# A change to a kernel

A Trainium2 kernel in Tile. Each change is traced through the code before it is run; then its result is given, and at the end why.

## The inputs

From the reference program:

~~~python
D_MODEL = 1024
BATCH = 1
SEQ = 256
DEPTH = 2
DEC_BATCH = 8
DEC_SEQ = 4
PAST_LEN = 2048
PAGE_SIZE = 128
CONV_CH = D_MODEL // 2
CONV_K = 31
RET_HEADS = 4
RET_DK = (D_MODEL // 2) // RET_HEADS
RET_DV = RET_DK
RET_QK = RET_HEADS * RET_DK
RET_WIDTH = RET_HEADS * RET_DV
MIX_WIDTH = CONV_CH + RET_WIDTH
MIX_IN = 2 * CONV_CH + 2 * RET_QK + 2 * RET_WIDTH
RET_CHUNK = 128
ROPE_BASE = 10000.0
D_FF = 4 * D_MODEL
N_MEM = 256
CA_HEADS = 4
CA_HEAD_DIM = D_MODEL // CA_HEADS
EPS = 1e-6
GN_EPS = 1e-5
kernel_name = "hymba_conformer_retnet_decoder_step"
F32 = jnp.float32
_drawn_inputs = setup_inputs
def setup_inputs(seed: int = 0) -> dict:
    key = jax.random.key(seed)
    ks = iter(jax.random.split(key, 40))
    def nrm(shape, scale):
        return jax.random.normal(next(ks), shape, F32) * scale
    def gain(shape):
        return 1.0 + 0.05 * jax.random.normal(next(ks), shape, F32)
    return {
        "x_prompt": nrm((BATCH, SEQ, D_MODEL), 1.0),
        "x_sample": nrm((DEC_BATCH, DEC_SEQ, D_MODEL), 1.0),
        "state_conv": nrm((DEPTH, DEC_BATCH, CONV_K - 1, CONV_CH), 0.5),
        "state_ret": nrm((DEPTH, DEC_BATCH, RET_HEADS, RET_DK, RET_DV), 0.3),
        "cache_mem_k": nrm((DEPTH, DEC_BATCH, N_MEM, CA_HEADS, CA_HEAD_DIM), 1.0),
        "cache_mem_v": nrm((DEPTH, DEC_BATCH, N_MEM, CA_HEADS, CA_HEAD_DIM), 1.0),
        "mem_prompt": nrm((BATCH, N_MEM, D_MODEL), 1.0),
        "g_ffn1": gain((DEPTH, D_MODEL)),
        "w1_ffn1": nrm((DEPTH, D_MODEL, D_FF), D_MODEL ** -0.5),
        "w3_ffn1": nrm((DEPTH, D_MODEL, D_FF), D_MODEL ** -0.5),
        "w2_ffn1": nrm((DEPTH, D_FF, D_MODEL), D_FF ** -0.5),
        "g_mix": gain((DEPTH, D_MODEL)),
        "w_in": nrm((DEPTH, D_MODEL, MIX_IN), D_MODEL ** -0.5),
        "conv_w": nrm((DEPTH, CONV_K, CONV_CH), CONV_K ** -0.5),
        "conv_b": nrm((DEPTH, CONV_CH), 0.02),
        "conv_ln_g": gain((DEPTH, CONV_CH)),
        "conv_ln_b": nrm((DEPTH, CONV_CH), 0.02),
        "ret_gn_g": gain((DEPTH, RET_HEADS, RET_DV)),
        "w_out": nrm((DEPTH, MIX_WIDTH, D_MODEL), MIX_WIDTH ** -0.5),
        "g_ca": gain((DEPTH, D_MODEL)),
        "g_mem": gain((DEPTH, D_MODEL)),
        "w_cq": nrm((DEPTH, D_MODEL, D_MODEL), D_MODEL ** -0.5),
        "w_ck": nrm((DEPTH, D_MODEL, D_MODEL), D_MODEL ** -0.5),
        "w_cv": nrm((DEPTH, D_MODEL, D_MODEL), D_MODEL ** -0.5),
        "w_co": nrm((DEPTH, D_MODEL, D_MODEL), D_MODEL ** -0.5),
        "g_ffn2": gain((DEPTH, D_MODEL)),
        "w1_ffn2": nrm((DEPTH, D_MODEL, D_FF), D_MODEL ** -0.5),
        "w3_ffn2": nrm((DEPTH, D_MODEL, D_FF), D_MODEL ** -0.5),
        "w2_ffn2": nrm((DEPTH, D_FF, D_MODEL), D_FF ** -0.5),
        "g_final": gain((D_MODEL,)),
    }
def setup_inputs(seed=0):
    import zlib
    import numpy as np
    out = dict(_drawn_inputs(seed))
    spreads = {}
    factors = {'conv_ln_b': 5.187, 'g_ca': 8.0}
    for name, (base, spread) in spreads.items():
        noise = np.random.default_rng([zlib.crc32(name.encode()), seed]).standard_normal(out[name].shape)
        drawn = base * np.exp(spread * noise) if base else spread * noise
        out[name] = __import__('jax').numpy.asarray(drawn.astype(out[name].dtype))
    for name, factor in factors.items():
        out[name] = (out[name] * factor).astype(out[name].dtype)
    return out
~~~

## The kernel

This version passes the check below. Parts that the changes do not touch are left out, as marked.

~~~python
from contextlib import ExitStack
import numpy as np
import concourse.bass as bass
import concourse.tile as tile
from concourse import mybir
from concourse._compat import with_exitstack
F32 = mybir.dt.float32
F32R = mybir.dt.float32r
AF = mybir.ActivationFunctionType
ALU = mybir.AluOpType
AX = mybir.AxisListType
PSUM = bass.MemoryType.PSUM
PASSES = [(e, u, w) for e in range(2) for u, w in ((0, 0), (1, 0), (0, 1))]
L = 2
NP = 256
NS = 32
NT = NP + NS
NB = 8
PAST = 2048
EPS = 1e-6
GN_EPS = 1e-5
CONV_K = 31
CA_SCALE = 256.0 ** -0.5
V_FFN1, V_MIX, V_CA, V_MEM, V_FFN2 = 0, 8, 16, 24, 32
V_CW, V_CB, V_LG, V_LB, V_GN = 40, 164, 168, 172, 176
NV = 180
WARM = 10
def _log_gamma():
    return np.log1p(-np.exp2(-5.0 - np.arange(4, dtype=np.float32))).astype(np.float32)
def _constants():
# ... lines 31 to 33 left out
    pos = np.concatenate(
        [np.arange(NP, dtype=np.float32), np.tile(PAST + np.arange(4, dtype=np.float32), NB)]
# ... lines 36 to 59 left out
    bmask = np.tile(b[:, None] == np.arange(NB)[None], (4, 1))
# ... lines 61 to 64 left out
    at, o = {}, 0
    for k, v in parts.items():
        at[k] = (o, v.shape[1])
# ... lines 68 to 70 left out
def trunk_kernel(ctx: ExitStack, tc: tile.TileContext, d, o, cat):
    nc = tc.nc
    V, S, P, G = nc.vector, nc.scalar, nc.tensor, nc.gpsimd
    gamma4 = [float(np.float32(np.exp(4.0 * float(g)))) for g in _log_gamma()]
    def pool(name, bufs, **kw):
        return ctx.enter_context(tc.tile_pool(name=name, bufs=bufs, **kw))
    const = pool("const", 1)
    xp = pool("xp", 1)
    rawp = pool("rawp", 5)
# ... lines 80 to 88 left out
    def page(shape, dt=F32):
        t = pgp.tile(shape, dt, tag="pg", name="pg")
        return t
    def tmp(shape=(128, NT), dt=F32):
        t = tmpp.tile(list(shape), dt, tag="tmp", name="tmp")
        return t
    def small(n):
        t = smallp.tile([128, n], F32, tag="small", name="small")
        return t
    def mm_bank():
        t = psm.tile([128, 512], F32, tag="mm", name="mm")
        return t
    def sm_bank():
        t = pss.tile([128, 512], F32, tag="sm", name="sm")
        return t
    def conv_bank():
        t = psc.tile([128, 512], F32, tag="cv", name="cv")
        return t
    def later(n):
        return tc.high_priority(offset=-n)
    def sooner(n):
        return tc.high_priority(offset=n)
    def tt(out, a, b, op):
        return V.tensor_tensor(out=out, in0=a, in1=b, op=op)
    def act(out, in_, func=AF.Copy, **kw):
        return S.activation(out=out, in_=in_, func=func, **kw)
    ncst = sum(w for _, w in cat.values())
    cst = const.tile([128, ncst], F32, name="cst")
    vec = const.tile([128, L * NV + 8], F32, name="vec")
    ones = const.tile([128, 128], F32, name="ones")
    epst = const.tile([128, 1], F32, name="epst")
    def C(name, a=0, n=None, rows=slice(0, 128)):
        off, w = cat[name]
        return cst[rows, off + a:off + (w if n is None else a + n)]
    def vcol(l, base, k):
        i = l * NV + base + k
        return vec[:, i:i + 1]
    def ident(n=128):
        return C("ident", 0, n, slice(0, n))
    tiles = []
    first = {}
    TAP_LATER = 500
    for l in range(L):
        for name, src, kind in (
            [("w13a", d["w13"][2 * l], "split"), ("w2a", d["w2"][2 * l], "split"),
             ("win", d["win"][l], "pool"), ("wck", d["wsq"][l, 1], "pool"),
             ("wcv", d["wsq"][l, 2], "split"), ("wout", d["wsq"][l, 0], "split"),
             ("wcq", d["wsq"][l, 3], "split"), ("wco", d["wsq"][l, 4, 0:1], "split"),
             ("vv", d["vv"][l], "raw"), ("wco1", d["wsq"][l, 4, 1:4], "split"),
             ("w13b", d["w13"][2 * l + 1], "split"), ("w2b", d["w2"][2 * l + 1], "split")]
        ):
            first[l, name] = len(tiles)
            for i in range(src.shape[0]):
                tiles.append((src[i], kind))
    NTL = len(tiles)
    raw, his, los = {}, {}, {}
    splits = [i for i, t in enumerate(tiles) if t[1] != "raw"]
    state = dict(load=0, hi=0, lo=0)
    raw_done = set()
    split_done = set()
    def pump(max_split=NTL):
        moved = True
        while moved:
            moved = False
            j = state["load"]
            if j < NTL and (j < 5 or (j - 5) in raw_done):
                t = rawp.tile([128, 2048], F32, tag="raw", name="raw")
                for sl in HEAD if j == 0 else pieces(1):
                    nc.sync.dma_start(out=t[:, sl], in_=tiles[j][0][:, sl])
                    if j == 0 and sl.start:
                        load_x(nc.sync)
                raw[j] = t
                if j == 2:
                    nc.sync.dma_start(out=vec, in_=d["vec"])
                if j == 6:
                    memt.extend(mem_load(p, nc.sync) for p in range(2))
                if j == 8:
                    nc.sync.dma_start(out=cst, in_=d["cst_tab"])
                state["load"] += 1
                moved = True
            n = state["hi"]
            if n < min(len(splits), max_split) and splits[n] in raw and (n < 3 or splits[n - 3] in split_done):
                t = hip.tile([128, 2048], F32R, tag="hi", name="hi")
                for sl in HEAD if n == 0 else pieces(4 if n == 1 else 2):
                    hi_ins[n] = act(t[:, sl], raw[splits[n]][:, sl])
                his[splits[n]] = t
                state["hi"] += 1
                moved = True
            n = state["lo"]
            if n < state["hi"] and (n < 2 or splits[n - 2] in split_done):
                i = splits[n]
                t = lop.tile([128, 2048], F32R, tag="lo", name="lo")
                on_pool = tiles[i][1] == "pool"
                for sl in HEAD if n == 0 else pieces(4 if on_pool or n == 1 else 2):
                    lo_ins[n] = (G if on_pool else V).tensor_tensor(
                        out=t[:, sl], in0=raw[i][:, sl], in1=his[i].bitcast(F32)[:, sl],
                        op=ALU.subtract)
                los[i] = t
                raw_done.add(i)
                raw.pop(i)
                state["lo"] += 1
                moved = True
    HEAD = [slice(0, 256), slice(256, 768), slice(768, 1280), slice(1280, 2048)]
    hi_ins, lo_ins = {}, {}
    def pieces(n):
        w = 2048 // n
        return [slice(w * q, w * q + w) for q in range(n)]
    def retire(i):
        if tiles[i][1] != "raw":
            split_done.add(i)
            his.pop(i)
            los.pop(i)
        else:
            raw_done.add(i)
            raw.pop(i)
        pump()
    def mm_pass(ps, w, i, col, k, x, start, stop):
        sl = slice(k * 256 + col * 128, k * 256 + col * 128 + 128)
        P.matmul(ps, lhsT=w[i][:, sl], rhs=x[k // 4][:, k % 4, :], start=start, stop=stop)
    def mm3(ps, i, col, k, xh, xl, start, stop):
        mm_pass(ps, his, i, col, k, xh, start, False)
        mm_pass(ps, los, i, col, k, xh, False, False)
        mm_pass(ps, his, i, col, k, xl, False, stop)
    proj_banks = []
    def proj(i, xh, xl, late=0, outer=False, spare=False, mid=None):
        pa, pb = (sm_bank(), sm_bank()) if spare else (mm_bank(), mm_bank())
        proj_banks[:] = [pa, pb]
        ps = (pa[:, :NT], pb[:, :NT])
        n = 8 - late
        order = ([(c, q) for q in range(n) for c in range(2)] if outer
                 else [(c, q) for c in range(2) for q in range(n)])
        for col, q in order:
            if mid and (col, q) == (0, 6):
                mid()
            mm3(ps[col], i, col, q, xh, xl, q == 0, q == 7)
        for q in range(n, 8):
            for col in range(2):
                mm_pass(ps[col], his, i, col, q, xh, False, False)
                mm_pass(ps[col], los, i, col, q, xh, False, False)
        for col in range(2):
            for q in range(n, 8):
                mm_pass(ps[col], his, i, col, q, xl, False, q == 7)
        return ps
    def rsqrt_from(ps, scale, n=NT, out=None):
        y, t = tmp(), tmp()
        act(y[:, :n], ps, AF.Abs_reciprocal_sqrt, scale=scale)
        tt(t[:, :n], y[:, :n], y[:, :n], ALU.mult)
        V.scalar_tensor_tensor(out=t[:, :n], in0=ps, scalar=-0.5 * scale, in1=t[:, :n],
                               op0=ALU.mult, op1=ALU.mult)
        V.scalar_tensor_tensor(out=out, in0=t[:, :n], scalar=1.5, in1=y[:, :n],
                               op0=ALU.add, op1=ALU.mult)
    def norm_scale(xh, xl, k, g):
        hi, lo = xh[k // 4][:, k % 4, :], xl[k // 4][:, k % 4, :]
        act(hi, X[:, k, :], AF.Copy, scale=g)
        V.scalar_tensor_tensor(out=lo, in0=X[:, k, :], scalar=g, in1=hi.bitcast(F32),
                               op0=ALU.mult, op1=ALU.subtract)
    def norm_chunk(xh, xl, acc, k, g):
        norm_scale(xh, xl, k, g)
        square_chunk(acc, X[:, k, :], k)
    def square_chunk(acc, src, k, n=NT):
        if isinstance(acc, list) and k == 7:
            t = tmp()
            act(t[:, :n], src, AF.Square)
            acc.append(t)
            return
        if isinstance(acc, list):
            acc = acc[0]
        if k == 0:
            act(acc[:, :n], src, AF.Square)
            return
        t = tmp()
        act(t[:, :n], src, AF.Square)
        return add_square(acc[:, :n], t[:, :n], k, 1024)
    def add_square(acc, t, k, width):
        if k == 1:
            V.scalar_tensor_tensor(out=acc, in0=acc, scalar=EPS * width / 128, in1=t,
                                   op0=ALU.add, op1=ALU.add)
        else:
            return tt(acc, acc, t, ALU.add)
    def new_rs():
        t = rsp.tile([128, NT], F32, tag="rs", name="rs", bufs=2)
        return t
    def rms_finish(acc, n=NT, out=None):
        b = sm_bank()
        P.matmul(b[:, :n], lhsT=ones, rhs=acc[:, :n], start=True, stop=True)
        rs = out if out is not None else new_rs()
        rsqrt_from(b[:, :n], 1.0 / 1024, n, rs[:, :n])
        return rs
    def new_xg():
        return [page([128, 4, NT], F32R) for _ in range(2)], [page([128, 4, NT], F32R) for _ in range(2)]
    def new_acc():
        t = rsp.tile([128, NT], F32, tag="acc", name="acc", bufs=2)
        return t
    def mem_load(p, q):
        t = page([128, 4, NP])
        q.dma_start(out=t, in_=d["memT"][:, 4 * p:4 * p + 4, :])
        return t
    memt = []
    def mem_squares():
        macc = new_acc()
        for kk in range(8):
            square_chunk(macc, memt[kk // 4][:, kk % 4, :], kk, NP)
        memt[:] = [macc]
    def ffn(l, which, xh, xl, acc, nxt):
        i0 = first[l, "w13" + which]
        gh, gl = [], []
        rs = None
        lead = l == 0 and which == "a"
        def gated(f, ps):
            t1, t3 = tmp(), tmp()
            tt(t1, ps[0], rs, ALU.mult)
            act(t1, t1, AF.Silu)
            out = tt(t3, ps[1], rs, ALU.mult)
            if lead and f == 2:
                with tc.issue_after(held[1].ins):
                    retire(i0 + f)
            elif not lead or f > 2:
                retire(i0 + f)
            if f % 4 == 0:
                gh.append(page([128, 4, NT], F32R))
                gl.append(page([128, 4, NT], F32R))
            tt(t3, t3, t1, ALU.mult)
            hi, lo = gh[-1][:, f % 4, :], gl[-1][:, f % 4, :]
            act(hi, t3)
            tt(lo, t3, hi.bitcast(F32), ALU.subtract)
            return out
        held, got = [], []
        for f in range(32):
            i = i0 + f
            early = lead and f == 2
            ps = proj(i, xh, xl, late=2 if f == 0 else 0, outer=f == 0 or lead and f == 1, spare=early,
                      mid=(lambda: got.append(rms_finish(acc))) if early else None)
            if lead and f < 2:
                held.append(ps)
                if f == 0:
                    retire(i)
                    with tc.issue_after(hi_ins[2].ins), tc.issue_after(lo_ins[2].ins), sooner(400):
                        for k in range(8):
                            tail = square_chunk(acc, X[:, k, :], k)
                        act(small(1), epst, AF.Abs_reciprocal_sqrt)
                else:
                    with tc.issue_after(tail.ins):
                        retire(i)
                continue
            if f == 0:
                rs = rms_finish(acc)
            if early:
                rs = got[0]
                for e in range(2):
                    held[e] = gated(e, held[e])
            if lead:
                if f == 8:
                    mem_squares()
                if f == 10:
                    macc = memt.pop()
                    rms_finish(macc, NP, mrs)
                    b = sm_bank()
                    for mc in range(2):
                        P.matmul(b[:, mc:mc + 1], lhsT=macc[:, 128 * mc:128 * mc + 128],
                                 rhs=ones[:, 0:1], start=True, stop=True)
                    rsqrt_from(b[:, 0:2], 1.0 / 1024, 2, mrt)
            gated(f, ps)
        i0 = first[l, "w2" + which]
        nh, nl = (None, None) if nxt is None else new_xg()
        nacc = new_acc() if nxt is not None else [new_acc()]
        for c in range(4):
            pa, pb = mm_bank(), mm_bank()
            ps = (pa[:, :NT], pb[:, :NT])
            for r in range(4):
                i = i0 + 4 * c + r
                for col in range(2):
                    for k in range(8):
                        mm3(ps[col], i, col, k, gh[2 * r:2 * r + 2], gl[2 * r:2 * r + 2],
                            r == 0 and k == 0, r == 3 and k == 7)
                if r < 3:
                    retire(i)
            for col in range(2):
                k = 2 * c + col
                V.scalar_tensor_tensor(out=X[:, k, :], in0=ps[col], scalar=0.5, in1=X[:, k, :],
                                       op0=ALU.mult, op1=ALU.add)
                if nxt is None:
                    square_chunk(nacc, X[:, k, :], k)
                    act(X[:, k, :], X[:, k, :], AF.Copy, scale=vec[:, L * NV + k:L * NV + k + 1])
                else:
                    norm_chunk(nh, nl, nacc, k, nxt(k))
            retire(i)
            if nxt is None and c == 2:
                act(small(1), X[:, 5, 0:1], AF.Abs_reciprocal_sqrt)
        return nh, nl, nacc
    def mixing(l, xh, xl, acc):
# ... lines 379 to 386 left out
        O = page([128, 8, 128])
        st = {}
        def glu(c, ps):
            t, g = ps[0], tmp()
            tt(g, ps[1], st["rs"], ALU.mult)
            act(g, g, AF.Sigmoid)
            tt(t, t, st["rs"], ALU.mult)
            tt(uP[:, c, 30:286], t[:, :NP], g[:, :NP], ALU.mult)
            tt(uS[:, c, :, 30:34], t[:, NP:].rearrange("p (b l) -> p b l", b=NB),
               g[:, NP:].rearrange("p (b l) -> p b l", b=NB), ALU.mult)
        def conv_sample(c, bank):
            w = bank[:, NT:NT + 32]
            act(w[:, 0:CONV_K], vec[:, l * NV + V_CW + 31 * c:l * NV + V_CW + 31 * c + CONV_K])
            pr = page([128, NB, 4, CONV_K])
            u = uS[:, c, :, 0:4]
            win = bass.AP(u.tensor, u.offset, [u.ap[0], (34, NB), (1, 4), (1, CONV_K)])
            wb = bass.AP(w.tensor, w.offset, [w.ap[0], (0, NB), (0, 4), (1, CONV_K)])
            tt(pr, wb, win, ALU.mult)
            ys = y[:, c, NP:NT]
            V.tensor_reduce(out=ys.rearrange("p (b l) -> p b l", b=NB), in_=pr, axis=AX.X, op=ALU.add)
# ... lines 407 to 430 left out
        def rot(ps, dst):
            b = sm_bank()[:, :NT]
            act(b[0:64, :], ps[64:128, :])
            act(b[64:128, :], ps[0:64, :])
            tt(dst, ps, st["cr"], ALU.mult)
            tt(b, b, st["sr"], ALU.mult)
            tt(dst, b, dst, ALU.add)
        def qk(h, ps):
            q, k = tmp(), tmp()
            rot(ps[0], q)
            rot(ps[1], k)
            act(ksam[:, h, :], k[:, NP:])
            act(qsam[:, h, :], q[:, NP:])
            G.tensor_tensor(out=qdz[:, h, :].rearrange("p (b s) -> p b s", s=36)[:, :, 0:4],
                            in0=q[:, NP:].rearrange("p (b l) -> p b l", l=4),
                            in1=C("qds", 32 * h, 32).rearrange("p (b l) -> p b l", l=4), op=ALU.mult)
            kq[h] = (q, k)
        def vg(h, ps):
            v, g = tmp(), tmp()
            tt(v, ps[0], st["rs"], ALU.mult)
            tt(g, ps[1], st["rs"], ALU.mult)
            act(sg[:, h, :], g, AF.Silu)
            act(vsam[:, h, :], v[:, NP:])
            vh[h] = v
        def rA(h):
            q, k = kq.pop(h)
            tp, sc = sm_bank(), sm_bank()
# ... lines 458 to 467 left out
            rp[h] = pg
        def rB(h):
            v = vh.pop(h)
            tp = sm_bank()
            for c in range(2):
                sl = slice(128 * c, 128 * c + 128)
                P.transpose(tp[:, sl], v[:, sl], ident())
            act(rp[h][:, 256:512], tp[:, 0:256])
        def rC(h):
            pg = rp.pop(h)
            ob = sm_bank()
# ... lines 479 to 490 left out
        bs = rsp.tile([128, 9, 6], F32, tag="bs", name="bs")
        mv9 = rsp.tile([128, 9, 2], F32, tag="mv9", name="mv9")
        def rS0():
            stk = st["stk"] = page([128, 2, 4, 96], F32R)
            ks = tmp([128, 4, NS])
            G.tensor_tensor(out=ks, in0=ksam, in1=C("kds").rearrange("p (h t) -> p h t", h=4), op=ALU.mult)
            for n, src in enumerate((ks, vsam)):
                hi = stk[:, n, :, 0:32]
                act(hi, src)
                act(stk[:, n, :, 64:96] if n else stk[:, n, :, 32:64], src)
                G.tensor_tensor(out=stk[:, n, :, 32:64] if n else stk[:, n, :, 64:96], in0=src,
                                in1=hi.bitcast(F32), op=ALU.subtract)
# ... lines 503 to 525 left out
        def rS2():
# ... lines 527 to 536 left out
            OS = tmp([128, 128])
# ... lines 538 to 540 left out
        def rS3(e):
            for h in range(4):
                b = sm_bank()
                for n in range(2):
                    P.matmul(b[:, 256 * n:256 * n + 256], lhsT=st["kt"][:, 128 * h:128 * h + 128],
                             rhs=st["ve"][2 * e + n][0:96, :, h, :], start=True, stop=True)
                t = s0[h][:, 4 * e:4 * e + 4, :].rearrange("p b v -> p (b v)")
                V.scalar_tensor_tensor(out=t, in0=t, scalar=gamma4[h], in1=b,
                                       op0=ALU.mult, op1=ALU.add)
                if e == 1:
                    G.dma_start(out=o["rets"][l, h], in_=s0[h])
        def gn():
# ... lines 553 to 565 left out
            for n in range(9):
                t = O[:, n, :] if n < 8 else st["OS"]
                act(t, t, AF.Identity, scale=r[:, n:n + 1], bias=nm[:, n:n + 1])
        mh, ml = [None] * 2, [None] * 2
        def gate():
            mh[1], ml[1] = page([128, 4, NT], F32R), page([128, 4, NT], F32R)
            sb = sm_bank()
            P.transpose(sb[:, 0:128], st["OS"], ident())
            for e in range(2):
                b = sm_bank()
                for n in range(4):
                    P.transpose(b[:, 128 * n:128 * n + 128], O[:, 4 * e + n, :], ident())
                for h in (2 * e, 2 * e + 1):
                    t = sg[:, h, :]
                    V.scalar_tensor_tensor(out=t[:, :NP], in0=b[:, 256 * (h % 2):256 * (h % 2) + 256],
                                           scalar=vcol(l, V_GN, h), in1=t[:, :NP],
                                           op0=ALU.mult, op1=ALU.mult)
                    V.scalar_tensor_tensor(out=t[:, NP:], in0=sb[:, 32 * h:32 * h + 32],
                                           scalar=vcol(l, V_GN, h), in1=t[:, NP:],
                                           op0=ALU.mult, op1=ALU.mult)
                    act(mh[1][:, h, :], t)
                    tt(ml[1][:, h, :], t, mh[1][:, h, :].bitcast(F32), ALU.subtract)
        def c1():
            b = sm_bank()
            for c in range(4):
                act(y[:, c, NP:], y[:, c, NP:], AF.Identity, bias=vcol(l, V_CB, c))
            ya, yb = tmp(), tmp()
            tt(ya, y[:, 0, :], y[:, 1, :], ALU.add)
            tt(yb, y[:, 2, :], y[:, 3, :], ALU.add)
            tt(ya, ya, yb, ALU.add)
            P.matmul(b[:, :NT], lhsT=ones, rhs=ya, start=True, stop=True)
            mu = tmp()
            act(mu, b[:, :NT], AF.Copy, scale=1.0 / 512)
            for c in range(4):
                tt(y[:, c, :], y[:, c, :], mu, ALU.subtract)
                t = tmp()
                act(t, y[:, c, :], AF.Square)
                if c:
                    add_square(sq, t, c, 512)
                else:
                    sq = t
            st["sq"] = sq
        def c2():
            b = sm_bank()
            P.matmul(b[:, :NT], lhsT=ones, rhs=st["sq"], start=True, stop=True)
            r = tmp()
            rsqrt_from(b[:, :NT], 1.0 / 512, NT, r)
            mh[0], ml[0] = page([128, 4, NT], F32R), page([128, 4, NT], F32R)
            for c in range(4):
                t = y[:, c, :]
                tt(t, t, r, ALU.mult)
                act(t, t, AF.Silu, scale=vcol(l, V_LG, c), bias=vcol(l, V_LB, c))
                V.tensor_copy(out=mh[0][:, c, :], in_=t)
                tt(ml[0][:, c, :], t, mh[0][:, c, :].bitcast(F32), ALU.subtract)
        mn = [None] * 4
        def mem(p):
            st["mem", p] = mem_load(p, nc.scalar)
        def memn(p):
            t = st.pop(("mem", p))
            for kk in range(4 * p, 4 * p + 4):
                if kk % 2 == 0:
                    mn[kk // 2] = page([128, 2, 2, NP], F32R)
                g, src = vcol(l, V_MEM, kk), t[:, kk - 4 * p, :]
                hi, lo = mn[kk // 2][:, kk % 2, 0, :], mn[kk // 2][:, kk % 2, 1, :]
                act(hi, src, AF.Copy, scale=g)
                V.scalar_tensor_tensor(out=lo, in0=src, scalar=g, in1=hi.bitcast(F32),
                                       op0=ALU.mult, op1=ALU.subtract)
        mk, mv, cvb = [None] * 2, [None] * 2, [None] * 2
        def ck_tile(n):
            i = first[l, "wck"] + n
            if n % 2 == 0:
                mk[n // 2] = page([128, 4, NP])
            for col in range(2):
                b = mm_bank()
                for kk in range(8):
                    sl = slice(kk * 256 + col * 128, kk * 256 + col * 128 + 128)
                    m = mn[kk // 2][:, kk % 2]
                    P.matmul(b[:, :NP], lhsT=his[i][:, sl], rhs=m[:, 0, :], start=kk == 0, stop=False)
                    P.matmul(b[:, :NP], lhsT=his[i][:, sl], rhs=m[:, 1, :], start=False, stop=False)
                    P.matmul(b[:, :NP], lhsT=los[i][:, sl], rhs=m[:, 0, :], start=False, stop=kk == 7)
                c = 2 * n + col
                tt(mk[c // 4][:, c % 4, :], b[:, :NP], mrs, ALU.mult)
            retire(i)
            if n % 2:
                G.dma_start(out=o["memk"][l, n // 2], in_=mk[n // 2])
        def cv_tile(n):
            i, cb = first[l, "wcv"] + n, n // 2
            for mc in range(2):
# ... lines 654 to 658 left out
                for e in range(4):
                    kk, sl = 4 * (n % 2) + e, slice(e * 512, e * 512 + 512)
                    mh_, ml_ = (mn[kk // 2][:, kk % 2, u, 128 * mc:128 * mc + 128] for u in range(2))
                    P.matmul(b, lhsT=mh_, rhs=his[i][:, sl], start=kk == 0, stop=False)
                    P.matmul(b, lhsT=ml_, rhs=his[i][:, sl], start=False, stop=False)
                    P.matmul(b, lhsT=mh_, rhs=los[i][:, sl], start=False, stop=kk == 7)
                if n % 2:
                    act(mv[mc][:, 512 * cb:512 * cb + 512], b, AF.Copy, scale=mrt[:, mc:mc + 1])
# ... lines 667 to 669 left out
                    G.dma_start(out=o["memv"][l, 128 * mc:128 * mc + 128, :], in_=mv[mc])
        def load_s0():
            for h in range(4):
                t = page([128, NB, 128])
                G.dma_start(out=t, in_=d["s0"][l, h])
                s0.append(t)
        def u_out():
            G.dma_start(out=o["convp"][l], in_=uP[:, :, 256:286])
            for c in range(4):
                G.dma_start(out=o["convs"][l, :, c], in_=uS[:, c, :, 4:34])
        def at(f, *a):
            return lambda: f(*a)
        steps = {
            4: [u_out], 5: [at(mem, 0), at(mem, 1)], 6: [at(rA, 0)], 7: [at(rB, 0)],
            8: [at(rC, 0), at(rA, 1)], 9: [at(rB, 1), at(memn, 0)], 10: [at(rC, 1), at(rA, 2), at(memn, 1)],
            11: [rS0, at(rB, 2), load_s0], 12: [at(rC, 2), at(rA, 3)], 13: [at(rB, 3), rS1],
            14: [at(rC, 3), rS2], 15: [gn], 16: [at(rS3, 0), c1], 17: [gate], 18: [at(rS3, 1), c2],
        }
        for n in range(20):
            if n < 12:
                i = i0 + n
                ps = proj(i, xh, xl, late=2 if n == 0 else 0)
                if n == 0:
                    st["rs"] = rs = rms_finish(acc)
                    st["cr"], st["sr"] = misc[:, 0:NT], misc[:, NT:2 * NT]
                    tt(st["cr"], C("cos"), rs, ALU.mult)
                    tt(st["sr"], C("sin"), rs, ALU.mult)
                if n < 4:
                    glu(n, ps)
                    bank = proj_banks[0]
                    with later(TAP_LATER):
                        conv_sample(n, bank)
                        if n % 2:
                            for f in conv_prompt(n - 1):
                                f()
                elif n % 2 == 0:
                    qk((n - 4) // 2, ps)
                else:
                    vg((n - 4) // 2, ps)
                retire(i)
            elif n < 16:
                ck_tile(n - 12)
            else:
                cv_tile(n - 16)
            for s in steps.get(n, ()):
# ... lines 715 to 719 left out
        for n in range(0, 4, 2):
            pair = []
            for e in range(2):
                pa, pb = mm_bank(), mm_bank()
                pair.append((pa[:, :NT], pb[:, :NT]))
            for ks in (range(4, 8), range(4)):
                for e in range(2):
# ... lines 727 to 738 left out
    def load_k(l, h):
        kt[h] = [page([128, 4, NP]) for _ in range(4)]
        for e in range(4):
            G.dma_start(out=kt[h][e], in_=d["kT"][l, h, e])
    def cross(l, xh, xl, acc, mk, mv, nxt):
        i0 = first[l, "wcq"]
        qs, ms, vs, ps_ = {}, {}, {}, {}
        qz = [page([128, 4, NT]) for _ in range(2)]
        for p in range(2):
            G.memset(qz[p], 0.0)
        pp = [None] * 2
        sc = sm_bank()
        def softmax(s3, p3, n):
            mx, sm = small(n), small(n)
            V.reduce_max(out=mx, in_=s3, axis=AX.X)
            V.tensor_scalar(out=mx, in0=mx, scalar1=-CA_SCALE, scalar2=None, op0=ALU.mult)
            for e in range(n):
                act(p3[:, e, :], s3[:, e, :], AF.Exp, scale=CA_SCALE, bias=mx[:, e:e + 1],
                    accum_out=sm[:, e:e + 1])
            rc = small(n)
            V.reciprocal(out=rc, in_=sm)
            for e in range(n):
                V.tensor_scalar(out=p3[:, e, :], in0=p3[:, e, :], scalar1=rc[:, e:e + 1],
                                scalar2=None, op0=ALU.mult)
        def split_into(src, part, whole):
            hi, lo = whole[:, part, :], whole[:, slice(part.start + 2, part.stop + 2), :]
            act(hi, src)
            tt(lo, src, hi.bitcast(F32), ALU.subtract)
        def split_mk(h):
            ms[h] = page([128, 4, NP], F32R)
            split_into(mk[h // 2][:, 2 * (h % 2):2 * (h % 2) + 2, :], slice(0, 2), ms[h])
        def split_mv(h):
            vs[h] = page([128, 4, NP], F32R)
            for mc in range(2):
                split_into(mv[mc][:, None, 256 * h:256 * h + 256], slice(mc, mc + 1), vs[h])
        def s_sample(h):
            for g in range(2):
                for dc in range(2):
                    c = 2 * h + dc
                    for r in range(4):
                        a = 36 * (4 * g + r) - 4 * g
                        P.matmul(sc[32 * r:32 * r + 32, :NP], lhsT=qz[c // 4][:, c % 4, a:a + 32],
                                 rhs=kt[h][2 * dc + g][:, r, :], start=h == 0 and g == 0 and dc == 0,
                                 stop=h == 3 and g == 1 and dc == 1, tile_position=(0, 32 * r))
            kt.pop(h)
        def s_prompt(h):
            b = sm_bank()
            for lt in range(2):
                for n, (dc, u, w) in enumerate(PASSES):
                    P.matmul(b[:, 256 * lt:256 * lt + 256],
                             lhsT=qs[h][:, 2 * u + dc, 128 * lt:128 * lt + 128],
                             rhs=ms[h][:, 2 * w + dc, :], start=n == 0, stop=n == 5)
            if h % 2 == 0:
                pp[h // 2] = page([128, 4, NP])
            softmax(b.rearrange("p (t m) -> p t m", t=2), pp[h // 2][:, 2 * (h % 2):2 * (h % 2) + 2, :], 2)
        rs = None
        for n in range(4):
            i = i0 + n
            ps = proj(i, xh, xl, late=2 if n == 0 else 0)
            if n == 0:
                rs = rms_finish(acc)
            for col in range(2):
                c = 2 * n + col
                if col == 0:
                    qs[n] = page([128, 4, NP], F32R)
                q = tmp()
                tt(q[:, :NP], ps[col][:, :NP], rs[:, :NP], ALU.mult)
                split_into(q[:, None, :NP], slice(col, col + 1), qs[n])
                tt(qz[c // 4][:, c % 4, :].rearrange("p (b s) -> p b s", s=36)[:, :, 8 * n:8 * n + 4],
                   ps[col][:, NP:].rearrange("p (b l) -> p b l", l=4),
                   rs[:, NP:].rearrange("p (b l) -> p b l", l=4), ALU.mult)
            retire(i)
            split_mk(n)
            if n:
                s_prompt(n - 1)
                s_sample(n - 1)
            if 1 <= n:
                load_k(l, n + 1) if n < 3 else None
        psam = page([128, 1, NP])
        for h in range(2):
            split_mv(h)
        s_sample(3)
        with sooner(300):
            softmax(sc[:, :NP].rearrange("p (t m) -> p t m", t=1), psam, 1)
        s_prompt(3)
        pz = [page([128, 4, NT]) for _ in range(2)]
        for mc in range(2):
            G.memset(pz[mc], 0.0)
        ah, al = new_xg()
        def tr(h):
            b = mm_bank()
            for lt in range(2):
                for mc in range(2):
                    P.transpose(b[:, 256 * mc + 128 * lt:256 * mc + 128 * lt + 128],
                                pp[h // 2][:, 2 * (h % 2) + lt, 128 * mc:128 * mc + 128], ident())
            ps_[h] = page([128, 4, NP], F32R)
            split_into(b.rearrange("p (a b) -> p a b", a=2), slice(0, 2), ps_[h])
            if h > 1:
                split_mv(h)
        def pv(h):
            for dc in range(2):
                c = 2 * h + dc
                ob = mm_bank()
                for n, (mc, u, w) in enumerate(PASSES):
                    P.matmul(ob[:, :NP], lhsT=vs[h][:, 2 * u + mc, 128 * dc:128 * dc + 128],
                             rhs=ps_[h][:, 2 * w + mc, :], start=n == 0, stop=n == 5)
                hi = ah[c // 4][:, c % 4, :NP]
                act(hi, ob[:, :NP])
                tt(al[c // 4][:, c % 4, :NP], ob[:, :NP], hi.bitcast(F32), ALU.subtract)
        def tr_sample():
            tb = sm_bank()
            for mc in range(2):
                P.transpose(tb[:, 128 * mc:128 * mc + 128], psam[:, 0, 128 * mc:128 * mc + 128], ident())
            for mc in range(2):
                for g in range(2):
                    V.tensor_copy(
                        out=pz[mc].rearrange("p h (b s) -> p h b s", s=36)[:, :, 4 * g:4 * g + 4, 0:4],
                        in_=tb[:, 128 * mc:128 * mc + 128].rearrange(
                            "p (r h g l) -> p g h r l", r=4, h=4, g=2)[:, g])
        so = sm_bank()
        i0 = first[l, "vv"]
        def pv_sample(b):
            for mc in range(2):
                for h in range(4):
                    P.matmul(so[32 * h:32 * h + 32, :256], lhsT=pz[mc][:, h, 32 * b:32 * b + 32],
                             rhs=raw[i0 + b][:, 1024 * mc + 256 * h:1024 * mc + 256 * h + 256],
                             start=b == 0 and mc == 0, stop=b == NB - 1 and mc == 1,
                             tile_position=(0, 32 * h))
            retire(i0 + b)
        def o_sample():
            sx = tmp([128, 256])
            act(sx, so[:, :256])
            tb = sm_bank()
            for dc in range(2):
                P.transpose(tb[:, 128 * dc:128 * dc + 128], sx[:, 128 * dc:128 * dc + 128], ident())
            for p in range(2):
                src = tb[:, 0:256].rearrange("p (d h t) -> p h d t", d=2, h=4)[:, 2 * p:2 * p + 2]
                hi = ah[p].rearrange("p (h d) t -> p h d t", d=2)[:, :, :, NP:]
                lo = al[p].rearrange("p (h d) t -> p h d t", d=2)[:, :, :, NP:]
                act(hi, src)
                tt(lo, src, hi.bitcast(F32), ALU.subtract)
        tr(0)
        tr(1)
        with sooner(300):
            tr_sample()
        tr(2)
# ... lines 885 to 889 left out
        pv(1)
        for b in range(5, 8):
            pv_sample(b)
        with later(40):
            pv(2)
        o_sample()
        with later(40):
            pv(3)
        nh, nl = new_xg()
        nacc = new_acc()
        for n in range(4):
            i = first[l, "wco1"] + n - 1 if n else first[l, "wco"]
            ps = proj(i, ah, al, late=2 if n == 0 else 0)
            for col in range(2):
                kk = 2 * n + col
                tt(X[:, kk, :], ps[col], X[:, kk, :], ALU.add)
                norm_chunk(nh, nl, nacc, kk, nxt(kk))
            retire(i)
        return nh, nl, nacc
    xg = xp.tile([128, 8 + 8 * NT], F32, name="X")
    X = xg[:, 8:].rearrange("p (k t) -> p k t", k=8)
    mrs = rsp.tile([128, NP], F32, tag="mrs", name="mrs")
    mrt = rsp.tile([128, 2], F32, tag="mrt", name="mrt")
    xq = [(0, 8 + NT), (8 + NT, 8 + 3 * NT), (8 + 3 * NT, 8 + 5 * NT), (8 + 5 * NT, 8 + 8 * NT)]
    def load_x(q):
        a, b = xq.pop(0)
        q.dma_start(out=xg[:, a:b], in_=d["xT"][:, a:b])
    load_x(nc.scalar)
    G.memset(ones, 1.0)
    G.memset(epst, GN_EPS)
    act(small(1), epst, AF.Silu)
    warm = sm_bank()
    for n in range(WARM):
        P.matmul(warm[:, 0:128], lhsT=ones, rhs=ones, start=True, stop=True)
    xh, xl = new_xg()
    acc = new_acc()
    pump(1)
    for k in range(8):
        norm_scale(xh, xl, k, xg[:, k:k + 1])
    pump()
    for l in range(L):
        xh, xl, acc = ffn(l, "a", xh, xl, acc, lambda k: vcol(l, V_MIX, k))
        xh, xl, acc, mk, mv = mixing(l, xh, xl, acc)
        xh, xl, acc = cross(l, xh, xl, acc, mk, mv, lambda k: vcol(l, V_FFN2, k))
        last = l == L - 1
        xh, xl, acc = ffn(l, "b", xh, xl, acc,
                          None if last else lambda k: vcol(l + 1, V_FFN1, k))
    b, rs = sm_bank(), new_rs()
    for n, t in enumerate(acc):
        P.matmul(b[:, :NT], lhsT=ones, rhs=t, start=n == 0, stop=n == len(acc) - 1)
    rsqrt_from(b[:, :NT], 1.0 / 1024, NT, rs)
    for n, (a, e) in enumerate(((0, 1), (1, 4), (4, 7), (7, 8))):
        tt(X[:, a:e, :], X[:, a:e, :], bass.AP(rs.tensor, rs.offset, [rs.ap[0], (0, e - a), (1, NT)]),
           ALU.mult)
        (S if n % 2 else nc.sync).dma_start(out=o["y"][:, a:e, :], in_=X[:, a:e, :])
_OUT = dict(
    y=(128, 8, NT), convp=(L, 128, 4, 30), convs=(L, 128, 4, NB, 30), retp=(L, 4, 128, 128),
    rets=(L, 4, 128, NB, 128), memk=(L, 2, 128, 4, NP), memv=(L, NP, 1024),
)
def _tiles(w, cols=256):
    *lead, kk, n = w.shape
    w = w.reshape(*lead, kk // 128, 128, n // cols, cols)
    nl = len(lead)
    w = w.transpose(*range(nl), nl + 2, nl + 1, nl, nl + 3)
    return w.reshape(*lead, n // cols, 128, -1)
def _fm(a):
    return a.reshape(-1, 8, 128).transpose(2, 1, 0)
# ... lines 957 to 971 left out
    def cols(v):
        return v.reshape(-1, 128).T
# ... lines 974 to 989 left out
def kernel(**inputs):
# ... lines 991 to 997 left out
    d = {
        k: nc.dram_tensor(k, v.shape, mybir.dt.from_np(v.dtype), kind="ExternalInput").ap()
        for k, v in arrays.items()
    }
    o = {k: nc.dram_tensor("o_" + k, s, F32, kind="ExternalOutput").ap() for k, s in _OUT.items()}
# ... lines 1003 to 1018 left out
~~~

## The check

Each version is built for the chip and then run in the instruction-level simulator with its race detector on. The run must end, and the outputs must be finite and agree with the reference within bounds. A version can fail by a data race, a semaphore race, a deadlock, NaN or inf, wrong values, a read of memory that it has not written, or a refusal by the build. The simulator fills memory that was never written with NaN and refuses most reads of bytes that still belong to an earlier tile. Tile gives a tile its slot at its first write; tiles of one tag take their slots in the order in which the code first writes them, while other ready work may be reordered; a deadlock over slots is found when the kernel is built. The race detector takes semaphore waits and drains, with what follows from them, as order. Queue order serves between TensorE's matmuls and transposes, except in the row-tile case below; on another engine it does not order a compute instruction's write after an earlier compute instruction's read, whatever the distance. It also counts as data races, when nothing orders them, two engines on one PSUM bank and 32-partition quadrant, reads included; two matmuls from different row tiles of one tiling mode into one bank and quadrant; and two Pool instructions in which different Q7 cores both read or both write the same 16 partitions, the cores being counted from each operand's start partition. A wait on an engine's compute instruction covers its earlier compute instructions. Most reads of SBUF or PSUM bytes last written under another tensor's name are refused, padding included.

## Change 1, to the kernel above

~~~diff
--- before.py
+++ after.py
@@ -116,6 +116,7 @@
     cst = const.tile([128, ncst], F32, name="cst")
     vec = const.tile([128, L * NV + 8], F32, name="vec")
     ones = const.tile([128, 128], F32, name="ones")
+    onesr = const.tile([128, 128], F32R, name="onesr")
     epst = const.tile([128, 1], F32, name="epst")
     def C(name, a=0, n=None, rows=slice(0, 128)):
         off, w = cat[name]
@@ -155,7 +156,7 @@
                 t = rawp.tile([128, 2048], F32, tag="raw", name="raw")
                 for sl in HEAD if j == 0 else pieces(1):
                     nc.sync.dma_start(out=t[:, sl], in_=tiles[j][0][:, sl])
-                    if j == 0 and sl.start:
+                    if j == 0 and sl.start > 256:
                         load_x(nc.sync)
                 raw[j] = t
                 if j == 2:
@@ -223,7 +224,7 @@
             mm3(ps[col], i, col, q, xh, xl, q == 0, q == 7)
         for q in range(n, 8):
             for col in range(2):
-                mm_pass(ps[col], his, i, col, q, xh, False, False)
+                mm_pass(ps[col], his, i, col, q, xh, q == 0, False)
                 mm_pass(ps[col], los, i, col, q, xh, False, False)
         for col in range(2):
             for q in range(n, 8):
@@ -268,9 +269,19 @@
     def new_rs():
         t = rsp.tile([128, NT], F32, tag="rs", name="rs", bufs=2)
         return t
-    def rms_finish(acc, n=NT, out=None):
-        b = sm_bank()
-        P.matmul(b[:, :n], lhsT=ones, rhs=acc[:, :n], start=True, stop=True)
+    def sum_rows(acc, n=NT):
+        b, hi, lo = sm_bank(), tmp(dt=F32R), tmp(dt=F32R)
+        act(hi[:, :n], acc[:, :n])
+        tt(lo[:, :n], acc[:, :n], hi[:, :n].bitcast(F32), ALU.subtract)
+        P.matmul(b[:, :n], lhsT=onesr, rhs=hi[:, :n], start=True, stop=False)
+        P.matmul(b[:, :n], lhsT=onesr, rhs=lo[:, :n], start=False, stop=True)
+        return b
+    def rms_finish(acc, n=NT, out=None, split=True):
+        if split:
+            b = sum_rows(acc, n)
+        else:
+            b = sm_bank()
+            P.matmul(b[:, :n], lhsT=ones, rhs=acc[:, :n], start=True, stop=True)
         rs = out if out is not None else new_rs()
         rsqrt_from(b[:, :n], 1.0 / 1024, n, rs[:, :n])
         return rs
@@ -317,7 +328,7 @@
             i = i0 + f
             early = lead and f == 2
             ps = proj(i, xh, xl, late=2 if f == 0 else 0, outer=f == 0 or lead and f == 1, spare=early,
-                      mid=(lambda: got.append(rms_finish(acc))) if early else None)
+                      mid=(lambda: got.append(rms_finish(acc, split=False))) if early else None)
             if lead and f < 2:
                 held.append(ps)
                 if f == 0:
@@ -341,7 +352,7 @@
                     mem_squares()
                 if f == 10:
                     macc = memt.pop()
-                    rms_finish(macc, NP, mrs)
+                    rms_finish(macc, NP, mrs, split=False)
                     b = sm_bank()
                     for mc in range(2):
                         P.matmul(b[:, mc:mc + 1], lhsT=macc[:, 128 * mc:128 * mc + 128],
@@ -586,14 +597,13 @@
                     act(mh[1][:, h, :], t)
                     tt(ml[1][:, h, :], t, mh[1][:, h, :].bitcast(F32), ALU.subtract)
         def c1():
-            b = sm_bank()
             for c in range(4):
                 act(y[:, c, NP:], y[:, c, NP:], AF.Identity, bias=vcol(l, V_CB, c))
             ya, yb = tmp(), tmp()
             tt(ya, y[:, 0, :], y[:, 1, :], ALU.add)
             tt(yb, y[:, 2, :], y[:, 3, :], ALU.add)
             tt(ya, ya, yb, ALU.add)
-            P.matmul(b[:, :NT], lhsT=ones, rhs=ya, start=True, stop=True)
+            b = sum_rows(ya)
             mu = tmp()
             act(mu, b[:, :NT], AF.Copy, scale=1.0 / 512)
             for c in range(4):
@@ -606,8 +616,7 @@
                     sq = t
             st["sq"] = sq
         def c2():
-            b = sm_bank()
-            P.matmul(b[:, :NT], lhsT=ones, rhs=st["sq"], start=True, stop=True)
+            b = sum_rows(st["sq"])
             r = tmp()
             rsqrt_from(b[:, :NT], 1.0 / 512, NT, r)
             mh[0], ml[0] = page([128, 4, NT], F32R), page([128, 4, NT], F32R)
@@ -679,9 +688,10 @@
                 G.dma_start(out=o["convs"][l, :, c], in_=uS[:, c, :, 4:34])
         def at(f, *a):
             return lambda: f(*a)
+        early = {8: [at(rC, 0), at(rA, 1)], 10: [at(rC, 1), at(rA, 2)]}
         steps = {
             4: [u_out], 5: [at(mem, 0), at(mem, 1)], 6: [at(rA, 0)], 7: [at(rB, 0)],
-            8: [at(rC, 0), at(rA, 1)], 9: [at(rB, 1), at(memn, 0)], 10: [at(rC, 1), at(rA, 2), at(memn, 1)],
+            9: [at(rB, 1), at(memn, 0)], 10: [at(memn, 1)],
             11: [rS0, at(rB, 2), load_s0], 12: [at(rC, 2), at(rA, 3)], 13: [at(rB, 3), rS1],
             14: [at(rC, 3), rS2], 15: [gn], 16: [at(rS3, 0), c1], 17: [gate], 18: [at(rS3, 1), c2],
         }
@@ -694,6 +704,8 @@
                     st["cr"], st["sr"] = misc[:, 0:NT], misc[:, NT:2 * NT]
                     tt(st["cr"], C("cos"), rs, ALU.mult)
                     tt(st["sr"], C("sin"), rs, ALU.mult)
+                for f in early.get(n, ()):
+                    f()
                 if n < 4:
                     glu(n, ps)
                     bank = proj_banks[0]
@@ -750,7 +762,7 @@
         sc = sm_bank()
         def softmax(s3, p3, n):
             mx, sm = small(n), small(n)
-            V.reduce_max(out=mx, in_=s3, axis=AX.X)
+            top = V.reduce_max(out=mx, in_=s3, axis=AX.X)
             V.tensor_scalar(out=mx, in0=mx, scalar1=-CA_SCALE, scalar2=None, op0=ALU.mult)
             for e in range(n):
                 act(p3[:, e, :], s3[:, e, :], AF.Exp, scale=CA_SCALE, bias=mx[:, e:e + 1],
@@ -760,6 +772,7 @@
             for e in range(n):
                 V.tensor_scalar(out=p3[:, e, :], in0=p3[:, e, :], scalar1=rc[:, e:e + 1],
                                 scalar2=None, op0=ALU.mult)
+            return top
         def split_into(src, part, whole):
             hi, lo = whole[:, part, :], whole[:, slice(part.start + 2, part.stop + 2), :]
             act(hi, src)
@@ -815,11 +828,12 @@
             if 1 <= n:
                 load_k(l, n + 1) if n < 3 else None
         psam = page([128, 1, NP])
-        for h in range(2):
-            split_mv(h)
+        split_mv(0)
         s_sample(3)
         with sooner(300):
-            softmax(sc[:, :NP].rearrange("p (t m) -> p t m", t=1), psam, 1)
+            first_of = softmax(sc[:, :NP].rearrange("p (t m) -> p t m", t=1), psam, 1)
+        with tc.issue_after(first_of.ins):
+            split_mv(1)
         s_prompt(3)
         pz = [page([128, 4, NT]) for _ in range(2)]
         for mc in range(2):
@@ -899,7 +913,7 @@
         nacc = new_acc()
         for n in range(4):
             i = first[l, "wco1"] + n - 1 if n else first[l, "wco"]
-            ps = proj(i, ah, al, late=2 if n == 0 else 0)
+            ps = proj(i, ah, al, late=0 if n else 8)
             for col in range(2):
                 kk = 2 * n + col
                 tt(X[:, kk, :], ps[col], X[:, kk, :], ALU.add)
@@ -915,9 +929,11 @@
         a, b = xq.pop(0)
         q.dma_start(out=xg[:, a:b], in_=d["xT"][:, a:b])
     load_x(nc.scalar)
+    load_x(nc.scalar)
     G.memset(ones, 1.0)
     G.memset(epst, GN_EPS)
     act(small(1), epst, AF.Silu)
+    G.tensor_copy(out=onesr, in_=ones)
     warm = sm_bank()
     for n in range(WARM):
         P.matmul(warm[:, 0:128], lhsT=ones, rhs=ones, start=True, stop=True)
~~~

### Trace

1. Hunks in order.
 - `onesr`: a new const F32R tile [128,128], 512 B per partition.
 - `sl.start > 256`: changes how many `load_x(nc.sync)` calls run at j == 0.
 - `proj` late loop: `start` becomes `q == 0`.
 - `sum_rows` and `rms_finish(split=)`: an F32R pair from tag `tmp`, two matmuls into one `sm` bank.
 - The `mid` lambda and the memory norm: `split=False`.
 - `c1`, `c2`: `sum_rows` in place of the fp32 matmul.
 - `early`/`steps`: rC and rA of n = 8 and n = 10 move ahead of `qk`.
 - `softmax` returns the `reduce_max`; `split_mv(1)` moves behind it under `issue_after`; the page order of `psam` and `vs[1]` changes.
 - `late=0 if n else 8` in the output projection of `cross`.
 - A second `load_x(nc.scalar)`, and `G.tensor_copy(out=onesr, in_=ones)`.

2. Who writes `onesr` before the first read? `G.tensor_copy` follows `G.memset(ones, 1.0)`. Both are Pool instructions starting at partition 0, so each core copies the 16 partitions it filled, and Tile tracks the dependency through `ones`. The first reader is a split `rms_finish`, far later: the lead `ffn` uses `split=False`, so the first is in `mixing`. Both operands are in SBUF, legal for GpSimd. The value 1.0 survives any rounding to F32R. All 128 columns are written. That closes the read of unwritten memory.

3. Are all four pieces of X loaded, each once? `HEAD` starts are 0, 256, 768, 1280. Before: one scalar call plus three sync calls. After: two scalar calls, then 768 and 1280 on sync, still four pops of the four entries in `xq`. The gains, columns 0 to 8, are in piece 0. `pump(1)` runs before the `norm_scale` loop, so all eight chunks have their writer in code before the first read. Other tiles use `pieces(1)` with start 0 and are guarded by `j == 0`. The count holds.

4. Accumulation with late = 8. `n = 0`, so `order` is empty. The loop runs q = 0..7. At q = 0, col 0: `his` with start True, then `los` with False; col 1 likewise in its own bank. The last loop adds `his` times `xl`, with stop at q = 7. That is 8 + 8 + 8 passes per column, the three products of `mm3`. For late = 2 the late q are 6 and 7, so the new `q == 0` is False, and `mm3` at q = 0 had already started the group. For late = 0 the loop is empty. Does a start in one column clear the other column's bits? The Trainium skill's PSUM page says first_mm clears the bank holding the output, over the quadrants written; `pa` and `pb` are different banks of tag `mm`. No partial sum is lost.

5. `sum_rows` values and shapes. `hi` is the rounded `acc` and `lo` the F32 residue rounded. The matmul of `onesr` with `hi` starts the group, and that with `lo` continues it over the same columns of the same bank, 288 fp32 = 1152 B, under 2 KiB. With n = 288 the columns written equal the columns read. Both matmul operands are F32R; no F32 operand is mixed in. The dropped residue of `lo` is far below the sums' own rounding. The list-valued `acc` of the last `ffn` goes to the final `ones` matmul, not to `sum_rows`. The memory norm keeps F32 `macc` with F32 `ones`.

6. Can the two extra `tmp` tiles starve the tag? The pool's size is in lines left out. A rough guide, not a strict bound, follows from the old code: in code order, at n = 6, `qk(1)` writes q1 and k1 while q0, k0 and v0 are still held, since `rA(0)` and `rB(0)` come later; that makes five live tiles at once. In `c1`, `OS`, `ya`, `hi` and `lo` are live together once `yb` is summed: four. In `c2`, `lo` reads `sq`, and `OS` has ended with `gate`; `sq`, `hi`, `lo` make three. `y`, `t` and `r` come afterwards, when `hi` and `lo` wait only for matmuls that need no further tmp slot. If slots were instead strictly cyclic, n = 6 would span q0, k0, v0, g0, q1, k1, six, and `sq` to `lo` spans sq, three `t`, hi, lo, also six. No cycle shows.

7. Moved retention steps. At n = 8, `rC(0)` needs rA at 6 and rB at 7; `rA(1)` needs `kq[1]` from n = 6. At n = 10, `rC(1)` needs rB at 9; `rA(2)` needs `kq[2]` from n = 8. `rA(3)` stays at 12 with `kq[3]` from 10. `steps.get(8, ())` returns the empty tuple. Between the old and new places stand only `qk` and `retire`, which allocate no page, so page order is kept: `memn(1)` still follows `rA(2)`. Bank order in tag `sm` changes, with rA's banks before the two `rot` banks. Would rA wait on those? It reads q1 and k1, already written, so it needs nothing from `qk(2)`. The bodies of rA and rC are partly left out. The printed dependencies are satisfied, and q1 and k1 are freed earlier.

8. `split_mv(1)` behind the maximum. The `reduce_max` needs `sc` complete, that is `s_sample(3)`, which reads `kt[3]` and `qz`; none depend on `vs[1]`. The NoSync edge binds only the Vector subtracts of `split_mv(1)`, so it points forward. Page first writes become vs[0], psam, vs[1]. `psam` ends at `tr_sample`, before `pv(1)` ends `vs[1]`, so the tile now first is the one released sooner. `kt[3]` can be released after `s_sample(3)`, without either. Data waits on `vs[1]` are still generated by Tile, so `pv(1)` reads it after both halves. Other code uses the same `.ins` from Vector results. No cycle forms.

9. PSUM sharing in the new code: `b` in `sum_rows` is written by TensorE, then read by ScalarE in `act` and by VectorE in `rsqrt_from`. Those accesses overlap in one tensor, so Tile serialises the engines on the bank. In `c1` the only reader is `mu`'s `act`. No unordered pair is left.

10. Weighing: every changed count closes, the operands are legal, and the new orders point forward. The riskiest access is the pair `hi`, `lo` in tag `tmp`, whose size is unprinted; in code order the live q, k and v tiles of n = 6 are already at least as many. Growth in SBUF is 512 B. The forecast is that the version passes, with slot supply as the remaining doubt.

Verdict before the run: it passes the check (chance of passing: 87 in 100).

### Result

The version passed the check.

## Why change 1 passed

A near version read memory that it had not written, or went out of bounds:

~~~text
RuntimeError: Attempt to read data for psum tensor mm_6152 (id: 194) accessed memory that's potentially conflicting with
  - mm_6102 (line 99, id: 189)
~~~

From that version to this one:

~~~diff
--- before.py
+++ after.py
@@ -225,5 +225,5 @@
         for q in range(n, 8):
             for col in range(2):
-                mm_pass(ps[col], his, i, col, q, xh, False, False)
+                mm_pass(ps[col], his, i, col, q, xh, q == 0, False)
                 mm_pass(ps[col], los, i, col, q, xh, False, False)
         for col in range(2):
~~~

The place that could most easily have broken is the output projection of `cross`, where `late=0 if n else 8` gives `late` = 8 at n = 0. Then `n = 8 - late` in `proj` is 0 and `order` is empty. `mm3`, which would pass `q == 0` as start, never runs for that tile, so the group opens in the late loop.

`mm_pass(ps[col], his, i, col, q, xh, q == 0, False)` starts it at q = 0 in each column's own bank. The `los` pass and everything after it accumulate. At `late=2` the late q are 6 and 7, so the new expression is False and the group begun by `mm3` is not reset.

The near version differs only in that argument, which was `False`. Every matmul of those two banks then lacked a start. The PSUM skill page gives the rule: a matmul without first_mm adds wherever the written bit is set, and a matmul with first_mm clears the bits.

The message, a read for `mm_6152` conflicting with `mm_6102`, names two tiles of the tag `mm`. It fits the first unstarted matmul adding onto an earlier tile's bytes. The message names no call site, but the changed argument can be True only when `late` is 8, and of the printed calls only this projection passes 8, so the one-argument difference places the fault here.

On a chip. No chip run of this version is shown, and a pass in the simulator leaves that open.

The trace in hindsight. The forecast was right. Step 4 decided it: it ran `late` = 8 by hand, found `order` empty, put start at q = 0 in both columns, counted 8 + 8 + 8 passes per column, and showed that `late` = 2 cannot restart the group. These counts hold.



Step 10 named the `hi`, `lo` pair in tag `tmp` as the riskiest access, while the near run shows the start argument that step 4 had closed. Step 6 could not see the `tmp` pool's size, and step 7 rested on partly left-out bodies of `rA` and `rC`. Step 6's strictly cyclic case is also incomplete: `OS` is held from `rS2` to `gate`, and `c1` writes nine more `tmp` tiles in between (`ya`, `yb`, `hi`, `lo`, `mu` and four `t`), a longer span than the six it names; Tile takes slots from a free pool, so that case did not carry the verdict. The pass settles both doubts for this build and simulator run: the slots sufficed and the moved steps held.

To carry over. When a change makes a matmul loop's leading part empty, find which matmul then comes first in each PSUM bank and check that it carries start, and that the same expression stays False where the group is already open.
